# A change to a kernel

A Trainium2 kernel in raw Bass. Each change is traced through the code before it is run; then its result is given, and at the end why.

## The inputs

From the reference program:

~~~python
D_MODEL = 1024
BATCH = 1
SEQ = 512
DEPTH = 2
DEC_BATCH = 8
DEC_SEQ = 4
PAST_LEN = 256
PAGE_SIZE = 128
N_AB = (DEPTH + 1) // 2
N_C = DEPTH // 2
D_A = D_MODEL // 2
H_B = 8
HEAD_DIM = (D_MODEL // 2) // H_B
D_B = H_B * HEAD_DIM
CONV_WIDTH = 31
D_IN_AB = 2 * D_A + 3 * D_B + H_B
D_MIX_AB = D_A + D_B
D_C = D_MODEL
H_C = 8
C_HD = D_C // H_C
CHUNK = 128
Q_BLOCK = 128
D_FF = 4 * D_MODEL
POOL_NUM = 5
POOL_DEN = 4
FORGET_BIAS_MEAN = 3.0
RMS_EPS = 1e-6
LN_EPS = 1e-5
ATTN_SCALE = HEAD_DIM ** -0.5
kernel_name = 'hybrid_conformer_fox_chunkmlp_step'
~~~

The reference program's inputs, by name, type and shape:

~~~text
x_prompt: float32 [1, 512, 1024]
x_sample: float32 [8, 4, 1024]
cache_k: float32 [1, 20, 128, 8, 64]
cache_v: float32 [1, 20, 128, 8, 64]
cache_logf: float32 [1, 20, 128, 8]
state_conv: float32 [1, 8, 30, 512]
page_table: int32 [8, 2]
norm_mix_g: float32 [2, 1024]
norm_ffn_g: float32 [2, 1024]
w_in_ab: float32 [1, 1024, 2568]
b_forget: float32 [1, 8]
q_norm_g: float32 [1, 64]
k_norm_g: float32 [1, 64]
conv_w: float32 [1, 31, 512]
conv_b: float32 [1, 512]
conv_ln_g: float32 [1, 512]
conv_ln_b: float32 [1, 512]
w_out_ab: float32 [1, 1024, 1024]
w_in_c: float32 [1, 1024, 2048]
sgu_ln_g: float32 [1, 1024]
sgu_ln_b: float32 [1, 1024]
w_spatial: float32 [1, 8, 128, 128]
b_spatial: float32 [1, 8, 128]
w_out_c: float32 [1, 1024, 1024]
w_ff_up: float32 [2, 1024, 4096]
w_ff_down: float32 [2, 4096, 1024]
~~~

## The kernel

This version passes the check below. Parts that the changes do not touch are left out, as marked.

~~~python
from contextlib import ExitStack
import concourse.bass as bass
from concourse import mybir
F32 = mybir.dt.float32
F32R = mybir.dt.float32r
BF16 = mybir.dt.bfloat16
I32 = mybir.dt.int32
# ... lines 8 to 15 stand in the diff
RMS_EPS = 1e-6
# ... lines 17 to 36 left out
        self.engine, self.sem, self.count = engine, sem, 0
# ... lines 38 to 41 left out
def build(nc, i, o):
    D = i["x_prompt"].shape[2]
    S = i["x_prompt"].shape[1]
    NB, NQ, _ = i["x_sample"].shape
    H, HD = i["cache_k"].shape[3:]
    PAGE = i["cache_k"].shape[2]
    PAGES = i["page_table"].shape[1]
    TAPS = i["conv_w"].shape[1]
    HIST = TAPS - 1
    DA = i["conv_w"].shape[2]
    FF = i["w_ff_up"].shape[2]
    NS = NB * NQ
    T = NS + S
    HALF = T // 2
    KT = D // P
    CT = DA // P
    QT = S // P
    TT = QT + 1
    CHUNKS = FF // D
    PAIRS = H // 2
# ... lines 62 to 67 left out
    N_GLU, N_NAT, N_OUT = 0, 8, 20
    N_FF = [28, 116]
    N_INC, N_OUTC, N_END = 92, 108, 180
    def ordinal(n):
        return n + KT + 1 if isinstance(n, int) and n < N_NAT else n - 3
    with ExitStack() as ctx:
        def sem(name):
            return ctx.enter_context(nc.semaphore(name))
        where = [nc.sbuf_base + (-nc.sbuf_base) % 64]
        def at(name, shape, dt, offset):
            return nc.alloc_sbuf_tensor_at(name, shape, dt, offset=offset)
# ... lines 79 to 88 left out
        TB = T * 4
        xT = sb("xT", [P, KT, T], F32)
# ... lines 91 to 94 left out
        r_all = sb("r_all", [P, T], F32)
        zone_sq = room(3 * TB)
        zone_t = room(4 * TB)
        ident = sb("ident", [P, P], F32)
# ... lines 99 to 106 left out
        vec = sb("vec", [P, 60], F32)
        conv_wT = sb("conv_wT", [P, CT, 32], F32)
# ... lines 109 to 121 left out
        cs_f = at("cs_f", [P, CT, T], F32, reg1 + KT * TB)
        vq_f = at("vq_f", [P, KT, T], F32, reg1 + KT * TB)
        x_nat = at("x_nat", [P, TT, D], F32, reg2)
        st_nat = at("st_nat", [P, 2, DA], F32, reg2 + TT * D * 4)
        rows = at("rows", [60, P], F32, reg2 + TT * D * 4 + 2 * DA * 4)
        cw_nat = at("cw_nat", [TAPS, DA], F32, reg2 + TT * D * 4 + 2 * DA * 4 + 512)
        qT = at("qT", [P, H, T], F32, reg2)
        c_f = at("c_f", [P, CT, T], F32, reg2 + KT * TB)
        y_nat = at("y_nat", [P, TT, D], F32, reg2)
        spare = reg2 + KT * TB + CT * TB
        ssq = at("ssq", [P, T], F32, zone_sq)
# ... lines 133 to 149 stand in the diff
        zone_pt = where[0]
        lf_pg = at("lf_pg", [P, PAGES, NB, H], F32, spare)
# ... lines 152 to 154 left out
        wf_raw = at("wf_raw", [P, KT, P], F32, zone_kT)
# ... lines 156 to 159 left out
        kn_T = at("kn_T", [P, PAIRS, NS], F32, reg1 + 4096)
        nf_T = at("nf_T", [H * NB, KS], F32, reg1 + 4608)
# ... lines 162 to 167 stand in the diff
        at_s = at("at_s", [P, PAIRS, NS], F32, zone_sq + 8 * KS)
        own = at("own", [P, 2, H * HD], F32, zone_t)
# ... lines 170 to 174 left out
        where[0] = zone_e
        v_f = sb("v_f", [P, KT, T], F32)
        vn_p = sb("vn_p", [P, QT, D], F32)
        vn_s = sb("vn_s", [NS, D], F32)
        ws_T = sb("ws_T", [P, H, P], F32)
        bs_b = sb("bs_b", [P, H, P], F32)
        ws4 = sb("ws4", [NS, H, NB, NQ], F32)
        ws4_r = sb("ws4_r", [NS, H, NQ], F32)
        ws_nat = at("ws_nat", [P, H, P], F32, where[0])
        rep4 = at("rep4", [NQ, NB, NQ], F32, where[0] + 4096)
        blk4 = at("blk4", [NS, NB, NQ], F32, where[0] + 4096 + 128)
# ... lines 186 to 191 stand in the diff
            rows_ = glu_s[:, c, :, :]
            return bass.AP(rows_.tensor, rows_.offset, [list(rows_.ap[0]), [HIST + NQ, NB], [1, NQ], [1, TAPS]])
# ... lines 194 to 196 left out
        hi_done, lo_done, tile_done, evac_done = sem("hi_done"), sem("lo_done"), sem("tile_done"), sem("evac_done")
# ... lines 198 to 204 left out
        consts, vec_in, vec_T, vec_ok = sem("consts"), sem("vec_in"), sem("vec_T"), sem("vec_ok")
        st_in, st_T, bc_in, wfg_in, wfg_ok = sem("st_in"), sem("st_T"), sem("bc_in"), sem("wfg_in"), sem("wfg_ok")
        x_in = [sem(f"x_in{g}") for g in range(4)]
        xc_done, prod_done, psum_red, bd_zero, prep_done, silu_done = (sem("xc_done"), sem("prod_done"), sem("psum_red"),
                                                                   sem("bd_zero"), sem("prep_done"), sem("silu_done"))
# ... lines 210 to 213 left out
        sig_done, glu_done, conv_done = sem("sig_done"), sem("glu_done"), sem("conv_done")
        glu_nT, glu_nat_ok = sem("glu_nT"), sem("glu_nat_ok")
        s_done, max_done, exp_done, p_ready, pT_done, pT_evac = (sem("s_done"), sem("max_done"), sem("exp_done"),
# ... lines 217 to 225 stand in the diff
        gh_done = sem("gh_done")
        csum_done, vsum_done, gl_done, vns_ok = sem("csum_done"), sem("vsum_done"), sem("gl_done"), sem("vns_ok")
        head_ok, gain_ok = sem("head_ok"), sem("gain_ok")
        own_done, own_T, ats_ok = sem("own_done"), sem("own_T"), sem("ats_ok")
        cm_done, cx_done, cs_done, cv_done, cr_done, cy_done, cyo_done = (sem("cm_done"), sem("cx_done"), sem("cs_done"),
                                                                       sem("cv_done"), sem("cr_done"), sem("cy_done"), sem("cyo_done"))
        ws_in, ws_Tps, ws_ok, w4_ps, w4_ok, bs_in = (sem("ws_in"), sem("ws_Tps"), sem("ws_ok"), sem("w4_ps"),
                                                    sem("w4_ok"), sem("bs_in"))
        g_done, vn_T, vn_ok, mix_done, mix_ok = sem("g_done"), sem("vn_T"), sem("vn_ok"), sem("mix_done"), sem("mix_ok")
        yT_done, y_ok, stored = sem("yT_done"), sem("y_ok"), sem("stored")
        vm_done, vx_done, vs_done, vv_done, vr_done, vy_done = (sem("vm_done"), sem("vx_done"), sem("vs_done"),
                                                             sem("vv_done"), sem("vr_done"), sem("vy_done"))
# ... lines 238 to 245 left out
        SMALL = ((V_MIX[0], i["norm_mix_g"].rearrange("l (k p) -> (l k) p", p=P)),
                 (V_FFN[0], i["norm_ffn_g"].rearrange("l (k p) -> (l k) p", p=P)),
                 (V_CB, col(i["conv_b"][0])), (V_CG, col(i["conv_ln_g"][0])), (V_CL, col(i["conv_ln_b"][0])),
                 (V_SG, col(i["sgu_ln_g"][0])), (V_SB, col(i["sgu_ln_b"][0])))
        @block.sync
        def _(sp):
            def load(b, even, lo, hi):
                if not (isinstance(b, int) and b < 2):
                    sp.wait_ge(lo_done, 2 * b - 2)
                for dst, src in (lo, hi):
# ... lines 256 to 269 stand in the diff
            sp.dma_start(pt_sb[:, :], i["page_table"].rearrange("(a b) g -> a (b g)", a=1)).then_inc(pt_in, 16)
            sp.wait_ge(pt_in, 16)
# ... lines 272 to 293 left out
            def gather(cache, slot, b, arrived):
                src = cache[0].rearrange("n k h d -> (n k) (h d)")
                for g in range(PAGES):
                    sp.dma_start(slot[:, g, :], src[bass.ds(page[PAGES * b + g] * PAGE, PAGE), :]).then_inc(arrived, 16)
# ... lines 298 to 317 stand in the diff
                up = i["w_ff_up"][layer].rearrange("(k p) n -> p k n", p=P)
# ... lines 319 to 344 left out
        def _(pool):
# ... lines 346 to 350 left out
            link = Chain(pool, pool_seq)
# ... lines 352 to 354 left out
            link(pool.memset(ident[:, :], 0.0))
            mask(ident[:, :], [[-1, P]], ALU.not_equal, 0, 1, 1.0)
# ... lines 357 to 367 stand in the diff
            pool.dma_start(bf_c[:, :], i["b_forget"].rearrange("a h -> h a")).then_inc(bc_in, 16)
# ... lines 369 to 409 left out
            for c in range(CT):
                pool.wait_ge(glu_done, c + 1)
                if c >= 2:
                    pool.wait_ge(psum_red, c - 1)
# ... lines 414 to 419 stand in the diff
                buf, head = nat_buf[0:n, m % 3], n_small[0:n, 4 + m % 2, :]
# ... lines 421 to 433 left out
# ... lines 434 to 455 stand in the diff
                if c < CT - 1:
                    link(a_)
            a_.then_inc(csum_done, 1)
# ... lines 459 to 472 left out
            for h in range(H):
# ... lines 474 to 497 stand in the diff
# ... lines 498 to 500 left out
        def _(pe):
# ... lines 502 to 527 left out
            for k in range(KT):
# ... lines 529 to 544 stand in the diff
                                      ident[0:4 * HIST, 0:4 * HIST])
# ... lines 546 to 676 left out
            for s in range(n_items):
# ... lines 678 to 685 left out
                if s == LN_VAR:
                    pe.wait_ge(cx_done, CT)
# ... lines 688 to 702 stand in the diff
                g, b4 = b // 4, b % 4
                out = ps[:, g, :]
                if b4 == 0:
# ... lines 706 to 716 left out
# ... lines 717 to 723 stand in the diff
                mm.then_inc(sc_done, 1)
# ... lines 725 to 747 left out
            def turn_values(g):
                pe.wait_ge(own_done, g + 1)
                for p2 in range(PAIRS):
                    mm = pe.transpose(ps[:, 3 + g, P * p2:P * p2 + P], own[:, g, P * p2:P * p2 + P], ident[:, :])
                mm.then_inc(own_T, 1)
# ... lines 753 to 764 left out
            for b in range(4, NB):
# ... lines 766 to 773 stand in the diff
                    pe.wait_ge(ml_done, PAIRS + 2)
# ... lines 775 to 813 left out
            for j in range(8):
# ... lines 815 to 817 left out
                if j == 2:
# ... lines 819 to 824 stand in the diff
                    pe.wait_ge(sqrt_done, 3)
                    column_sums(vq_f[:, 0, :], vsum_done, 1, vm_done)
# ... lines 827 to 856 stand in the diff
# ... lines 857 to 859 left out
        def _(act):
            link = Chain(act, act_seq)
# ... lines 862 to 876 left out
            def root(index):
                act.wait_ge(stat_done, index + 1)
                act.activation(two(r_all[:, :]), ps[:, 6:8, 0:HALF], ACT.Sqrt, bias=eps[:, 0:1], scale=1.0 / D)\
                   .then_inc(sqrt_done, 1)
            for r0, src in SMALL[0::2]:
                act.dma_start(rows[r0:r0 + src.shape[0], :], src).then_inc(vec_in, 16)
# ... lines 883 to 889 stand in the diff
# ... lines 890 to 896 left out
            act.activation(wf_hi[:, :, :], wf_raw[:, :, :], ACT.Copy).then_inc(wfg_ok, 1)
            split_hi(2, 2)
            act.wait_ge(consts, 1)
# ... lines 900 to 906 stand in the diff
                n = N_GLU + j
                act.wait_ge(evac_done, ordinal(n))
# ... lines 909 to 967 left out
            def copy_probs(s):
                h, q = s // QT, s % QT
                act.wait_ge(pT_done, s + 1)
                if q == 0 and h == 1:
                    act.wait_ge(psum_red, CT)
                if q == 0 and h >= 2:
                    act.wait_ge(pv_done, h - 1)
                dst = pT[h % 2][:, :].rearrange("p (j c) -> p j c", c=P)
                for_j = dst[:, q:q + 3 * q + 1:3, :] if q else dst[:, 0:1, :]
                act.activation(for_j, ps[:, 3 + s % 2, 0:P * (q + 1)].rearrange("p (j c) -> p j c", c=P), ACT.Copy)\
                   .then_inc(pT_evac, 1)
# ... lines 979 to 991 left out
            for s in range(H * QT):
# ... lines 993 to 1004 left out
# ... lines 1005 to 1021 stand in the diff
                               accum_out=rs[:, g:g + 1]).then_inc(sexp_done, 1)
            def sample_copy(g):
# ... lines 1024 to 1050 stand in the diff
            for j in range(8):
                n = N_OUT + j
                act.wait_ge(evac_done, ordinal(n))
# ... lines 1054 to 1084 left out
            ffn(0, 1)
# ... lines 1086 to 1093 stand in the diff
                dst = v_f[:, j, :] if j < 8 else u_f[:, j - 8, :]
                act.activation(dst, t_f[:, j % 2, :], ACT.Gelu_apprx_tanh).then_inc(g_done, 1)
                if j == 0:
                    for half in range(2):
                        act.wait_ge(ws_Tps, half + 1)
# ... lines 1099 to 1120 stand in the diff
                act.activation(A_hi[:, k, :], a_f[:, k % 2, :], ACT.Copy).then_inc(gh_done, 1)
            for j in range(8):
                n = N_OUTC + j
                act.wait_ge(evac_done, ordinal(n))
# ... lines 1125 to 1129 left out
        def _(dve):
# ... lines 1131 to 1133 left out
            def split_lo(j, n):
                dve.wait_ge(hi_done, n + 1)
                dve.tensor_tensor(w_lo[:, j % 4, :, :], w_raw[:, (j // 2) % 2, :, P * (j % 2):P * (j % 2) + P],
                                  w_hi[:, j % 4, :, :].bitcast(F32), ALU.subtract).then_inc(lo_done, 1)
# ... lines 1138 to 1145 left out
            def columns():
                dve.wait_ge(vec_T, 1)
                dve.tensor_copy(vec[:, :], ps[:, 4, 0:60]).then_inc(vec_ok, 1)
                dve.tensor_copy(conv_wT[:, :, 0:TAPS],
                                ps[:, 5, 0:32 * CT].rearrange("p (c w) -> p c w", w=32)[:, :, 0:TAPS]).then_inc(vec_ok, 1)
                dve.wait_ge(vec_ok, 1)
# ... lines 1152 to 1158 stand in the diff
# ... lines 1159 to 1182 left out
            def log_forget():
                dve.wait_ge(z_ok, 1)
                link(dve.tensor_scalar(gate[:, 3, :], gate[:, 0, :], bf_c[:, :], 0.0, ALU.add, ALU.min))
# ... lines 1186 to 1200 stand in the diff
                next_step[0] += steps
            def sum_taps(c):
                dve.wait_ge(prod_done, c + 1)
                link(dve.tensor_reduce(c_f[:, c, 0:NS], prod[c % 2][:, :, :, :].rearrange("p b q w -> p (b q) w"),
                                       AX_X, ALU.add))
                dve.tensor_scalar(c_f[:, c, 0:NS], c_f[:, c, 0:NS], vec[:, V_CB + c:V_CB + c + 1], None, ALU.add)\
                   .then_inc(psum_red, 1)
            next_step = [0]
            for j in range(8):
# ... lines 1210 to 1227 left out
                if j % 2 == 1:
# ... lines 1229 to 1231 left out
                    dve.tensor_tensor(glu_s[:, c, :, HIST:HIST + NQ],
                                      t_f[:, 0, 0:NS].rearrange("p (b q) -> p b q", b=NB),
# ... lines 1234 to 1241 stand in the diff
                    dve.wait_ge(fc_done, 1)
# ... lines 1243 to 1251 left out
            def head_factor(m):
# ... lines 1253 to 1256 left out
                dve.reciprocal(n_small[0:n, 4 + m % 2, :], n_small[0:n, 2 + m % 2, :]).then_inc(head_ok, 1)
# ... lines 1258 to 1275 stand in the diff
                dve.tensor_reduce(mx[:, s % 4:s % 4 + 1], ps[:, s % 3, 0:P * (s % QT + 1)], AX_X, ALU.max,
# ... lines 1277 to 1302 left out
            for s in range(H * QT):
                maximum(s)
                if s >= 1:
# ... lines 1306 to 1324 stand in the diff
            def sample_share(g):
# ... lines 1326 to 1334 stand in the diff
            def own_heads(g):
# ... lines 1336 to 1388 left out
            def ffn(layer, index):
                ffn_chunk(layer, 0, False, lambda: invert_r(index))
                with dve.Fori(1, CHUNKS - 1) as c:
# ... lines 1392 to 1399 stand in the diff
                if j >= 2:
                    dve.wait_ge(g_done, j - 1)
                evacuate_to(t_f[:, j % 2, :], j % 2).then_inc(evac_done, 1)
                split_lo(j + 3, n + 3)
                if j == 4:
                    dve.wait_ge(w4_ps, 1)
                    w4 = ps[0:NS, 4, 0:H * NQ].rearrange("p (h a q) -> p h a q", h=H, a=1).broadcast_to([NS, H, NB, NQ])
                    dve.tensor_tensor(ws4[:, :, :, :], w4,
                                      blk4[:, :, :].rearrange("p (a b) q -> p a b q", a=1).broadcast_to([NS, H, NB, NQ]),
                                      ALU.mult).then_inc(w4_ok, 1)
                if j in (8, 9):
                    dve.wait_ge(vm_done, 1)
# ... lines 1412 to 1436 stand in the diff
                    dve.wait_ge(gl_done, h - 1)
                dve.tensor_tensor(a_f[:, h % 2, :], u_f[:, h, :], v_f[:, h, :], ALU.mult).then_inc(gm_done, 1)
# ... lines 1439 to 1455 left out
    for name, shape in shapes:
# ... lines 1457 to 1460 left out
~~~

## The check

Each version is built for the chip and then run in the instruction-level simulator with its race detector on. The run must end, and the outputs must be finite and agree with the reference within bounds. A version can fail by a data race, a semaphore race, a deadlock, NaN or inf, wrong values, a read of memory that it has not written, or a refusal by the build. The simulator fills memory that was never written with NaN and refuses most reads of bytes that still belong to an earlier tile.

## Change 1, to the kernel above

~~~diff
--- before.py
+++ after.py
@@ -8,8 +8,8 @@
 ACT = mybir.ActivationFunctionType
 ALU = mybir.AluOpType
 AX_X = mybir.AxisListType.X
-CONV_GLU, CONV_QK, CONV_V, CONV_ATT = 3, 3, 3, 2
-LN_MEAN, LN_VAR = 19, 26
+CONV_GLU, CONV_QK, CONV_V, CONV_ATT = [4, 4, 2, 0], 2, 3, 1
+LN_MEAN, LN_VAR = 22, 29
 SGU_VAR = 3
 P = 128
 NEG = -1.0e30
@@ -133,17 +133,19 @@
         sq = at("sq", [P, 2, T], F32, zone_sq + TB)
         prob = at("prob", [P, 2, S], F32, zone_sq)
         prob_s = at("prob_s", [P, 2, KS], F32, zone_sq)
+        tap_out = at("tap_out", [P, S], F32, zone_sq + 8 * S)
+        assert 12 * S <= 3 * TB
         t_f = at("t_f", [P, 2, T], F32, zone_t)
         a_f = at("a_f", [P, 2, T], F32, zone_t + 2 * TB)
         junk = at("junk", [P, D], F32, zone_t)
         nat_raw = at("nat_raw", [P, 2, 256], F32, zone_t)
         nat_sq = at("nat_sq", [P, 2, 256], F32, zone_t + 2048)
-        k_pg = at("k_pg", [P, 2, PAGES, H * HD], F32, zone_t)
         zone_kT = where[0]
         kT = sb("kT", [P, H, T], F32)
         v_nat = sb("v_nat", [P, TT, H * HD], F32)
         zone_glu = where[0]
         glu_p = sb("glu_p", [P, CT, HIST + S], F32)
+        zone_gs = where[0]
         glu_s = sb("glu_s", [P, CT, NB, HIST + NQ], F32)
         zone_nb = where[0]
         nat_buf = sb("nat_buf", [P, 3, 4, HD + 2], F32)
@@ -162,6 +164,7 @@
         self_q = at("self_q", [H * NB, 2, P], F32, reg1 + 5760)
         assert 6784 <= CT * TB
         kc_T = [at(f"kc_T{s}", [P, PAIRS, NEWC], F32, zone_glu + 4096 * s) for s in range(2)]
+        k_pg = [at(f"k_pg{s}", [P, PAGES, H * HD], F32, a) for s, a in enumerate((zone_t, zone_t + 4096, zone_gs))]
         v_pg = [at(f"v_pg{b}", [P, PAGES, H * HD], F32, (zone_kT if b < 4 else reg2) + (b % 4) * 2 * TB)
                 for b in range(NB)]
         prod = [at(f"prod{s}", [P, NB, NQ, TAPS], F32, spare + 4 * NS * TAPS * s) for s in range(2)]
@@ -186,6 +189,9 @@
         assert where[0] + 4096 + 256 <= nc.sbuf_usable_end
         V_MIX, V_FFN, V_CB, V_CG, V_CL, V_SG, V_SB = [0, 8], [16, 24], 32, 36, 40, 44, 52
         ps = ctx.enter_context(nc.psum_tensor("ps", [P, 8, 512], F32))
+        V_STEPS = (CT - 1) * TAPS
+        MIX_BANK, MIX_BANK_S = (4, 5, 2), (6, 7, 3)
+        X_BANK = (0, 2, 6)
         def result(s):
             return ps[:, 2 * s:2 * s + 2, 0:HALF]
         def glu_window(c):
@@ -217,9 +223,9 @@
                                                                 sem("p_ready"), sem("pT_done"), sem("pT_evac"))
         pv_done, mh_done, ml_done = sem("pv_done"), sem("mh_done"), sem("ml_done")
         pt_in, lf_in = sem("pt_in"), sem("lf_in")
-        kpg_in = [sem(f"kpg_in{s}") for s in range(2)]
+        kpg_in = [sem(f"kpg_in{s}") for s in range(3)]
         vpg_in = [sem(f"vpg_in{b}") for b in range(NB)]
-        kcT_done, kcT_evac, sc_done = sem("kcT_done"), sem("kcT_evac"), sem("sc_done")
+        kcT_done, kcT_evac, sc_done = sem("kcT_done"), [sem("kcT_evac0"), sem("kcT_evac1")], sem("sc_done")
         fs_done, smp_ok, ss_done, smax_done, sexp_done, sp_ready = (sem("fs_done"), sem("smp_ok"), sem("ss_done"),
                                                                   sem("smax_done"), sem("sexp_done"), sem("sp_ready"))
         spT_done, spT_evac, spv_done = sem("spT_done"), sem("spT_evac"), sem("spv_done")
@@ -256,14 +262,15 @@
                     sp.dma_start(w_raw[:, even, dst[0]:dst[1], dst[2]:dst[3]], src).then_inc(raw_in[even], 16)
             def by_rows(w, c0):
                 return [((4 * s, 4 * s + 4, 0, 256), w[:, 4 * s:4 * s + 4, c0:c0 + 256]) for s in range(2)]
-            for r0, src in SMALL[1::2]:
-                sp.dma_start(rows[r0:r0 + src.shape[0], :], src).then_inc(vec_in, 16)
-            sp.dma_start(cw_nat[:, :], i["conv_w"][0]).then_inc(vec_in, 16)
             for g in range(4):
                 c0, c1 = 256 * g, 256 * g + 256
                 sp.dma_start(x_nat[0:NS, 0, c0:c1], i["x_sample"].rearrange("b q d -> (b q) d")[:, c0:c1]).then_inc(x_in[g], 16)
                 sp.dma_start(x_nat[:, 1:TT, c0:c1],
                              i["x_prompt"][0].rearrange("(t p) d -> p t d", p=P)[:, :, c0:c1]).then_inc(x_in[g], 16)
+                if g == 0:
+                    for r0, src in SMALL[1::2]:
+                        sp.dma_start(rows[r0:r0 + src.shape[0], :], src).then_inc(vec_in, 16)
+                    sp.dma_start(cw_nat[:, :], i["conv_w"][0]).then_inc(vec_in, 16)
                 if g % 2 == 1:
                     load(g // 2, g // 2, *[((0, KT, P * s, P * s + P), w_in[:, :, DA * s + P * (g // 2):DA * s + P * (g // 2) + P])
                                  for s in range(2)])
@@ -298,20 +305,24 @@
             def keys(b):
                 if b == 0:
                     sp.wait_ge(nat_ready, 4 * TT)
-                if b >= 2:
-                    sp.wait_ge(kcT_done, 2 * (b - 1))
-                gather(i["cache_k"], k_pg[:, b % 2], b, kpg_in[b % 2])
+                if b == 2:
+                    sp.wait_ge(psum_red, CT)
+                    sp.wait_ge(glu_nT, 2)
+                if b >= 3:
+                    sp.wait_ge(kcT_done, 2 * (b - 2))
+                gather(i["cache_k"], k_pg[b % 3], b, kpg_in[b % 3])
             for m in range(4):
                 b = N_OUT // 2 + m
-                if m == 3:
+                if m == 2:
                     keys(0)
                     keys(1)
+                    keys(2)
                     sp.wait_ge(prep_done, 1)
                     for j in range(4):
                         sp.wait_ge(s_done, QT * (2 * j + 2))
                         gather(i["cache_v"], v_pg[j], j, vpg_in[j])
                         gather(i["cache_v"], v_pg[4 + j], 4 + j, vpg_in[4 + j])
-                    for b2 in range(2, NB):
+                    for b2 in range(3, NB):
                         keys(b2)
                 load(b, b % 2, *by_rows(w_out, 256 * m))
             def ffn_blocks(layer):
@@ -357,11 +368,11 @@
             link(pool.memset(ones[:, :], 1.0))
             link(pool.memset(eps[:, 0:1], RMS_EPS))
             link(pool.memset(eps[:, 1:2], LN_EPS))
-            link(pool.memset(wf_raw[:, :, :], 0.0))
             pool.memset(r_nat[:, :], 1.0).then_inc(consts, 1)
             for g in range(2):
                 pool.dma_start(st_nat[0:4 * HIST, g, :],
                                i["state_conv"][0, 4 * g:4 * g + 4].rearrange("b w c -> (b w) c")).then_inc(st_in, 16)
+            link(pool.memset(wf_raw[:, :, :], 0.0))
             pool.dma_start(wf_raw[:, :, 0:H], w_in[:, :, 2 * DA + 3 * H * HD:]).then_inc(wfg_in, 16)
             pool.dma_start(qk_gain[:, 0, :], i["q_norm_g"][0:1, :].broadcast_to([P, HD])).then_inc(bc_in, 16)
             pool.dma_start(qk_gain[:, 1, :], i["k_norm_g"][0:1, :].broadcast_to([P, HD])).then_inc(bc_in, 16)
@@ -414,6 +425,20 @@
                 window = glu_window(c)
                 taps = conv_wT[:, c, 0:TAPS].rearrange("p (a b w) -> p a b w", a=1, b=1).broadcast_to([P, NB, NQ, TAPS])
                 pool.tensor_tensor(prod[c % 2][:, :, :, :], window, taps, ALU.mult).then_inc(prod_done, 1)
+            def conv_last(halves):
+                for u in range(half_step[0], min(half_step[0] + halves, 2 * TAPS)):
+                    tap, last = u // 2, c_f[:, CT - 1, NS:T]
+                    src = glu_p[:, CT - 1, tap:tap + S]
+                    if u == 0:
+                        link(pool.tensor_scalar(last, src, conv_wT[:, CT - 1, 0:1], vec[:, V_CB + CT - 1:V_CB + CT],
+                                                ALU.mult, ALU.add))
+                    elif tap and u % 2 == 0:
+                        link(pool.tensor_tensor(tap_out[:, :], src, conv_wT[:, CT - 1, tap:tap + 1].broadcast_to([P, S]),
+                                                ALU.mult))
+                    elif tap:
+                        link(pool.tensor_tensor(last, last, tap_out[:, :], ALU.add))
+                half_step[0] += halves
+            half_step = [0]
             for m in range(4 * TT):
                 blk, t = m // TT, m % TT
                 n = NS if t == 0 else P
@@ -434,22 +459,26 @@
                 pool.tensor_tensor(buf[:, :, 0:HD], buf[:, :, 0:HD],
                                    qk_gain[0:n, blk // 2:blk // 2 + 1, :].broadcast_to([n, 4, HD]), ALU.mult)\
                     .then_inc(nat_ready, 1)
-                if m >= 2 * TT:
+                if m < 2 * TT:
+                    conv_last(1)
+                else:
                     pool.wait_ge(nat_ready, m + 1)
                     h0 = 4 * (blk - 2)
                     dst = (o["k_sample"][0].rearrange("b q h d -> (b q) h d")[:, h0:h0 + 4, :] if t == 0 else
                            o["k_prompt"][0, 0, P * (t - 1):P * t, h0:h0 + 4, :])
                     pool.dma_start(dst, nat_buf[0:n, m % 3, :, 0:HD]).then_inc(k_stored[m % 3], 16)
+            conv_last(26)
             pool.wait_ge(nat_evac, 6 * TT)
             store(o["v_prompt"][0, 0].rearrange("(t p) h d -> p t (h d)", p=P), v_nat[:, 1:TT, :])
             store(o["v_sample"][0].rearrange("b q h d -> (b q) (h d)"), v_nat[0:NS, 0, :])
             pool.wait_ge(nat_done, 6 * TT)
             pool.memset(q_bd[:, :, :, :], 0.0).then_inc(bd_zero, 1)
-            pool.wait_ge(conv_done, CT * TAPS)
+            conv_last(2 * TAPS)
+            pool.wait_ge(conv_done, V_STEPS)
             pool.wait_ge(psum_red, CT)
             link(pool.tensor_tensor(cs_f[:, CT - 1, :], c_f[:, 0, :], c_f[:, 1, :], ALU.add))
             link(pool.tensor_tensor(cs_f[:, CT - 1, :], cs_f[:, CT - 1, :], c_f[:, 2, :], ALU.add))
-            pool.tensor_tensor(cs_f[:, CT - 1, :], cs_f[:, CT - 1, :], c_f[:, 3, :], ALU.add).then_inc(csum_done, 1)
+            pool.tensor_tensor(cs_f[:, CT - 1, :], cs_f[:, CT - 1, :], c_f[:, CT - 1, :], ALU.add).then_inc(csum_done, 1)
             for c in range(1, CT):
                 pool.wait_ge(cs_done, c + 1)
                 a_ = pool.tensor_tensor(cs_f[:, 0, :], cs_f[:, 0, :], cs_f[:, c, :], ALU.add)
@@ -474,24 +503,19 @@
                 sel_ = pool.affine_select(out=ws_T[:, h, :], in_=ws_T[:, h, :], compare_op=ALU.is_ge, fill=0.0,
                                           base=0, pattern=[[1, P]], channel_multiplier=-1)
             sel_.then_inc(ws_masked, 1)
-            for index in range(2):
-                for k in range(1, KT):
-                    if index == 0:
-                        pool.wait_ge(g_done, k + 1)
-                        first = v_f[:, 0, :] if k == 1 else vq_f[:, 0, :]
-                        a_ = pool.tensor_tensor(vq_f[:, 0, :], first, v_f[:, k, :], ALU.add)
-                    else:
-                        pool.wait_ge(vs_done, k + 1)
-                        a_ = pool.tensor_tensor(vq_f[:, 0, :], vq_f[:, 0, :], vq_f[:, k, :], ALU.add)
-                    if k < KT - 1:
-                        link(a_)
-                a_.then_inc(vsum_done, 1)
+            for k in range(1, KT):
+                pool.wait_ge(g_done, k + 1)
+                first = v_f[:, 0, :] if k == 1 else vq_f[:, 0, :]
+                a_ = pool.tensor_tensor(vq_f[:, 0, :], first, v_f[:, k, :], ALU.add)
+                if k < KT - 1:
+                    link(a_)
+            a_.then_inc(vsum_done, 1)
             base = 8 * CHUNKS
             for k in range(KT):
                 pool.wait_ge(gh_done, k + 1)
                 pool.tensor_tensor(A_lo[:, k, :], a_f[:, k % 2, :], A_hi[:, k, :].bitcast(F32), ALU.subtract)\
                     .then_inc(gl_done, 1)
-            pool.wait_ge(vns_ok, KT)
+            pool.wait_ge(vns_ok, 3)
             store(o["chunk_v"][0].rearrange("b q d -> (b q) d"), vn_s[:, :])
             square_sums()
             for s in range(3):
@@ -529,16 +553,18 @@
                 if k == 2:
                     turn_vectors()
                 pe.wait_ge(x_in[k // 2], 32)
-                if k >= 2:
-                    pe.wait_ge(evac_done, k - 1)
-                    pe.wait_ge(xc_done, k - 1)
+                if k >= 3:
+                    pe.wait_ge(evac_done, k - 2)
+                    pe.wait_ge(xc_done, k - 2)
                 for t in range(TT):
                     n, (c0, c1) = (NS if t == 0 else P), tok(t)
                     bank, off = (0, c0) if t < 3 else (1, c0 - tok(3)[0])
-                    mm = pe.transpose(ps[:, 2 * (k % 2) + bank, off:off + n], x_nat[0:n, t, P * k:P * k + P],
+                    mm = pe.transpose(ps[:, X_BANK[k % 3] + bank, off:off + n], x_nat[0:n, t, P * k:P * k + P],
                                       ident[0:n, 0:n])
                 mm.then_inc(tile_done, 1)
             pe.wait_ge(st_in, 32)
+            pe.wait_ge(evac_done, 6)
+            pe.wait_ge(xc_done, 6)
             for g in range(2):
                 for c in range(CT):
                     mm = pe.transpose(ps[:, 6 + g, 120 * c:120 * c + 4 * HIST], st_nat[0:4 * HIST, g, P * c:P * c + P],
@@ -688,15 +714,14 @@
                     column_sums(cs_f[:, 0, :], csum_done, 2, cv_done)
             values(H - 1)
             def turn_pages(b):
-                pe.wait_ge(kpg_in[b % 2], 32 * (b // 2 + 1))
+                pe.wait_ge(kpg_in[b % 3], 32 * (b // 3 + 1))
                 for g in range(PAGES):
-                    u = 2 * b + g
-                    if u >= 2:
-                        pe.wait_ge(kcT_evac, u - 1)
+                    if b >= 1:
+                        pe.wait_ge(kcT_evac[g], b)
                     else:
                         pe.wait_ge(pT_evac, H * QT)
                     for p2 in range(PAIRS):
-                        mm = pe.transpose(ps[:, 3 + g, P * p2:P * p2 + P], k_pg[:, b % 2, g, P * p2:P * p2 + P],
+                        mm = pe.transpose(ps[:, 3 + g, P * p2:P * p2 + P], k_pg[b % 3][:, g, P * p2:P * p2 + P],
                                           ident[:, :])
                     mm.then_inc(kcT_done, 1)
             def sample_scores(b):
@@ -717,7 +742,8 @@
                     for p2 in range(PAIRS):
                         pe.matmul(out[:, NEWC:KS], q_bd[:, p2, 4 * g:4 * g + 4, :].rearrange("p b c -> p (b c)"), kn_T[:, p2, :],
                                   start=False, stop=False, skip_group_check=True)
-                pe.wait_ge(kcT_evac, 2 * (b + 1))
+                for g_ in range(PAGES):
+                    pe.wait_ge(kcT_evac[g_], b + 1)
                 for p2 in range(PAIRS):
                     mm = pe.matmul(out[HQ * b4:HQ * b4 + HQ, 0:NEWC], q_bd[:, p2, b, :], kc_T[b % 2][:, p2, :],
                                    start=False, stop=(p2 == PAIRS - 1), skip_group_check=True)
@@ -766,8 +792,9 @@
                 sample_values(b)
                 if b == 4:
                     turn_values(0)
-            turn_values(1)
             def merged_ready(k):
+                if k == 1:
+                    turn_values(1)
                 if k < CT:
                     pe.wait_ge(cyo_done, k + 1)
                 else:
@@ -819,6 +846,18 @@
                     pe.wait_ge(ws_masked, 1)
                     pe.matmul(ps[0:NS, 4, 0:H * NQ], rep4[:, :, :].rearrange("p b j -> p (b j)"),
                               ws_T[0:NQ, :, 0:NQ], start=True, stop=True).then_inc(w4_ps, 1)
+            def turn_v(k):
+                pe.wait_ge(vy_done, k + 1)
+                if k == 0:
+                    pe.wait_ge(w4_ok, 1)
+                    pe.wait_ge(vr_done, 1)
+                if k >= 3:
+                    pe.wait_ge(vn_ok, k - 2)
+                if k and k % 3 == 0:
+                    pe.wait_ge(vns_ok, k // 3)
+                for c in range(QT):
+                    pe.transpose(ps[:, 4 + k % 3, P * c:P * c + P], v_f[:, k, NS + P * c:NS + P * c + P], ident[:, :])
+                pe.transpose(ps[0:NS, 7, P * (k % 3):P * (k % 3) + P], v_f[:, k, 0:NS], ident[:, :]).then_inc(vn_T, 1)
             for j in range(8):
                 tile(j, N_INC + 8 + j, B_hi, B_lo)
                 if j == 0:
@@ -827,30 +866,21 @@
                 if j == SGU_VAR:
                     pe.wait_ge(vx_done, KT)
                     column_sums(vq_f[:, 0, :], vsum_done, 2, vv_done)
-            for k in range(KT):
-                pe.wait_ge(vy_done, k + 1)
-                if k == 0:
-                    pe.wait_ge(w4_ok, 1)
-                if k >= 2:
-                    pe.wait_ge(vn_ok, k - 1)
-                    pe.wait_ge(vns_ok, k - 1)
-                for c in range(QT):
-                    mm = pe.transpose(ps[:, 4 + k % 2, P * c:P * c + P], v_f[:, k, NS + P * c:NS + P * c + P], ident[:, :])
-                mm.then_inc(vn_T, 1)
-                if k == 0:
-                    pe.wait_ge(vr_done, 1)
-                mm = pe.transpose(ps[0:NS, 6 + k % 2, 0:P], v_f[:, k, 0:NS], ident[:, :])
-                mm.then_inc(vn_T, 1)
+                if j >= 5:
+                    for k in range(3 * (j - 5), min(KT, 3 * (j - 4))):
+                        turn_v(k)
             for h in range(H):
                 if h == 0:
                     pe.wait_ge(vn_ok, KT)
-                    pe.wait_ge(vns_ok, KT)
-                if h >= 2:
-                    pe.wait_ge(mix_ok, h - 1)
+                    pe.wait_ge(vns_ok, 3)
+                if h >= 3:
+                    pe.wait_ge(mix_ok, h - 2)
+                if h == 2:
+                    pe.wait_ge(evac_done, ordinal(N_INC + 15))
                 for c in range(QT):
-                    pe.matmul(ps[:, 4 + h % 2, P * c:P * c + P], vn_p[:, c, P * h:P * h + P], ws_T[:, h, :],
+                    pe.matmul(ps[:, MIX_BANK[h % 3], P * c:P * c + P], vn_p[:, c, P * h:P * h + P], ws_T[:, h, :],
                               start=True, stop=True)
-                pe.matmul(ps[:, 6 + h % 2, 0:NS], vn_s[:, P * h:P * h + P], ws4[:, h].rearrange("p b q -> p (b q)"),
+                pe.matmul(ps[:, MIX_BANK_S[h % 3], 0:NS], vn_s[:, P * h:P * h + P], ws4[:, h].rearrange("p b q -> p (b q)"),
                           start=True, stop=True).then_inc(mix_done, 1)
             base = 8 * CHUNKS
             for j in range(8):
@@ -883,7 +913,7 @@
             c3 = tok(3)[0]
             for k in range(KT):
                 act.wait_ge(tile_done, k + 1)
-                act.activation(xT[:, k, c3:T], ps[:, 2 * (k % 2) + 1, 0:T - c3], ACT.Copy).then_inc(xc_done, 1)
+                act.activation(xT[:, k, c3:T], ps[:, X_BANK[k % 3] + 1, 0:T - c3], ACT.Copy).then_inc(xc_done, 1)
                 act.wait_ge(evac_done, k + 1)
                 act.wait_ge(xc_done, k + 1)
                 act.wait_ge(vec_ok, 1)
@@ -900,7 +930,8 @@
             for t in range(TT):
                 n = NS if t == 0 else P
                 link(act.activation(x_nat[0:n, t, :], x_nat[0:n, t, :], ACT.Square, accum_out=r_nat[0:n, t:t + 1]))
-            root(0)
+                if t == 2:
+                    root(0)
             split_hi(3, 3)
             act.activation(r_nat[:, :], r_nat[:, :], ACT.Sqrt, bias=eps[:, 0:1], scale=1.0 / D).then_inc(rn_sqrt, 1)
             for j in range(8):
@@ -1005,17 +1036,17 @@
                 if s in (LN_MEAN + 3, LN_MEAN + 4):
                     conv_square(2 * (s - LN_MEAN - 3))
                     conv_square(2 * (s - LN_MEAN - 3) + 1)
+            copy_probs(H * QT - 1)
             act.wait_ge(cv_done, 1)
             act.activation(two(r_all[:, :]), ps[:, 6:8, 0:HALF], ACT.Sqrt, bias=eps[:, 1:2], scale=1.0 / DA)\
                .then_inc(cr_done, 1)
-            copy_probs(H * QT - 1)
             pair_hi(PAIRS - 1)
-            def page_copy(b, g):
-                act.wait_ge(kcT_done, 2 * b + g + 1)
+            def page_copy(b):
+                act.wait_ge(kcT_done, 2 * b + 1)
                 if b >= 2:
                     act.wait_ge(sc_done, b - 1)
-                act.activation(kc_T[b % 2][:, :, P * g:P * g + P],
-                               ps[:, 3 + g, :].rearrange("p (a c) -> p a c", a=PAIRS), ACT.Copy).then_inc(kcT_evac, 1)
+                act.activation(kc_T[b % 2][:, :, 0:P], ps[:, 3, :].rearrange("p (a c) -> p a c", a=PAIRS), ACT.Copy)\
+                   .then_inc(kcT_evac[0], 1)
             def sample_exp(g):
                 act.wait_ge(smax_done, g + 1)
                 act.activation(prob_s[:, g, :], ps[:, g, 0:KS], ACT.Exp, bias=mx[:, g:g + 1],
@@ -1024,27 +1055,26 @@
                 act.wait_ge(spT_done, g + 1)
                 act.activation(p_sT[:, g, 0:2, :], ps[:, 2, 0:2 * P].rearrange("p (a c) -> p a c", a=2), ACT.Copy)
                 act.activation(p_sT[0:NS, g, 2, :], ps[0:NS, 2, 2 * P:3 * P], ACT.Copy).then_inc(spT_evac, 1)
-            act.wait_ge(conv_done, CT * TAPS)
+            act.wait_ge(conv_done, V_STEPS)
             act.wait_ge(glu_nT, 2)
+            act.wait_ge(csum_done, 2)
             for b in range(NB):
-                page_copy(b, 0)
-                page_copy(b, 1)
-                if b in (3, 4):
-                    for c in (2 * (b - 3), 2 * (b - 3) + 1):
-                        act.wait_ge(cy_done, c + 1)
-                        act.activation(c_f[:, c, :], c_f[:, c, :], ACT.Silu, bias=vec[:, V_CL + c:V_CL + c + 1],
-                                       scale=vec[:, V_CG + c:V_CG + c + 1]).then_inc(silu_done, 1)
+                page_copy(b)
                 if b == 5:
                     sample_exp(0)
             for s in range(3):
                 act.wait_ge(k_stored[s], 16 * len([m for m in range(2 * TT, 4 * TT) if m % 3 == s]))
             sample_copy(0)
             sample_exp(1)
+            for c in range(CT):
+                act.wait_ge(cy_done, c + 1)
+                act.activation(c_f[:, c, :], c_f[:, c, :], ACT.Silu, bias=vec[:, V_CL + c:V_CL + c + 1],
+                               scale=vec[:, V_CG + c:V_CG + c + 1]).then_inc(silu_done, 1)
+            sample_copy(1)
             act.wait_ge(sc_done, NB)
             for c in range(CT):
                 act.wait_ge(silu_done, c + 1)
                 act.activation(A_hi[:, c, :], c_f[:, c, :], ACT.Copy).then_inc(cyh_done, 1)
-            sample_copy(1)
             for g in range(2):
                 act.wait_ge(ats_ok, g + 1)
                 act.activation(A_hi[:, CT:KT, 16 * g:16 * g + 16], at_s[:, :, 16 * g:16 * g + 16], ACT.Copy).then_inc(mh_done, 1)
@@ -1086,8 +1116,15 @@
             def v_square(k):
                 act.wait_ge(vx_done, k + 1)
                 act.activation(vq_f[:, k, :], v_f[:, k, :], ACT.Square).then_inc(vs_done, 1)
+            def v_copy(k):
+                act.wait_ge(vn_T, k + 1)
+                act.activation(vn_p[:, :, P * k:P * k + P], ps[:, 4 + k % 3, :].rearrange("p (c f) -> p c f", c=QT),
+                               ACT.Copy).then_inc(vn_ok, 1)
             for j in range(16):
                 n = N_INC + j
+                if j >= 14:
+                    for k in range(3 * (j - 14), 3 * (j - 13)):
+                        v_copy(k)
                 if j == 0:
                     root(2)
                 act.wait_ge(evac_done, ordinal(n))
@@ -1099,22 +1136,20 @@
                         act.activation(ws_T[:, 4 * half:4 * half + 4, :],
                                        ps[:, 4 + half, :].rearrange("p (h c) -> p h c", h=4), ACT.Copy).then_inc(ws_ok, 1)
                 split_hi(j, n + 4)
-                if j in (9, 10):
-                    for k in range(4 * (j - 9), 4 * (j - 8)):
+                if j == 9:
+                    for k in range(KT):
                         v_square(k)
-                if j == 9 + SGU_VAR:
+                if j == 8 + SGU_VAR:
                     act.wait_ge(vv_done, 1)
                     act.activation(two(ssq[:, :]), ps[:, 6:8, 0:HALF], ACT.Sqrt, bias=eps[:, 1:2], scale=1.0 / D)\
                        .then_inc(vr_done, 1)
-                if j >= 10 + SGU_VAR and 3 * (j - 10 - SGU_VAR) < KT:
-                    for k in range(3 * (j - 10 - SGU_VAR), min(KT, 3 * (j - 9 - SGU_VAR))):
+                if 9 + SGU_VAR <= j < 11 + SGU_VAR:
+                    for k in range(4 * (j - 9 - SGU_VAR), 4 * (j - 8 - SGU_VAR)):
                         act.wait_ge(vm2_done, k + 1)
                         act.activation(v_f[:, k, :], v_f[:, k, :], ACT.Identity, bias=vec[:, V_SB + k:V_SB + k + 1],
                                        scale=vec[:, V_SG + k:V_SG + k + 1]).then_inc(vy_done, 1)
-            for k in range(KT):
-                act.wait_ge(vn_T, 2 * k + 1)
-                act.activation(vn_p[:, :, P * k:P * k + P], ps[:, 4 + k % 2, :].rearrange("p (c f) -> p c f", c=QT),
-                               ACT.Copy).then_inc(vn_ok, 1)
+            for k in range(6, KT):
+                v_copy(k)
             base = 8 * CHUNKS
             for k in range(KT):
                 act.wait_ge(gm_done, k + 1)
@@ -1152,7 +1187,7 @@
             c3 = tok(3)[0]
             for k in range(KT):
                 dve.wait_ge(tile_done, k + 1)
-                dve.tensor_copy(xT[:, k, 0:c3], ps[:, 2 * (k % 2), 0:c3]).then_inc(evac_done, 1)
+                dve.tensor_copy(xT[:, k, 0:c3], ps[:, X_BANK[k % 3], 0:c3]).then_inc(evac_done, 1)
                 if k == 1:
                     columns()
                 if k >= 1:
@@ -1186,15 +1221,15 @@
                 dve.wait_ge(ln_ok, 1)
                 dve.tensor_tensor(gate[:, 3, :], gate[:, 3, :], gate[:, 2, :], ALU.subtract).then_inc(logT_ok, 1)
             def conv(steps):
-                for u in range(next_step[0], min(next_step[0] + steps, CT * TAPS)):
-                    pair, tap, c = u // (2 * TAPS), u % (2 * TAPS) // 2, 2 * (u // (2 * TAPS)) + u % 2
+                for u in range(next_step[0], min(next_step[0] + steps, V_STEPS)):
+                    tap, c = (u // 2, u % 2) if u < 2 * TAPS else (u - 2 * TAPS, 2)
                     if tap == 0:
                         dve.wait_ge(glu_done, c + 1)
                         dve.wait_ge(consts, 2)
                         dve.tensor_scalar(c_f[:, c, NS:T], glu_p[:, c, 0:S], conv_wT[:, c, 0:1],
                                           vec[:, V_CB + c:V_CB + c + 1], ALU.mult, ALU.add).then_inc(conv_done, 1)
                     else:
-                        dve.wait_ge(conv_done, u - 1)
+                        dve.wait_ge(conv_done, u - 1 if c < 2 else u)
                         dve.scalar_tensor_tensor(out=c_f[:, c, NS:T], in0=glu_p[:, c, tap:tap + S],
                                                  scalar=conv_wT[:, c, tap:tap + 1], in1=c_f[:, c, NS:T],
                                                  op0=ALU.mult, op1=ALU.add).then_inc(conv_done, 1)
@@ -1234,8 +1269,7 @@
                                       a_f[:, 0, 0:NS].rearrange("p (b q) -> p b q", b=NB), ALU.mult)
                     dve.tensor_tensor(glu_new[:, c, :], t_f[:, 0, 0:NS], a_f[:, 0, 0:NS], ALU.mult).then_inc(glu_done, 1)
                 if 4 <= j:
-                    if j < 7:
-                        conv(CONV_GLU)
+                    conv(CONV_GLU[j - 4])
                     if j % 2 == 0:
                         sum_taps(j // 2 - 2)
                 if j == 6:
@@ -1258,18 +1292,17 @@
             split_lo(11, 11)
             dve.wait_ge(glu_done, CT)
             dve.wait_ge(fc_ok, 1)
-            sum_taps(2)
-            sum_taps(3)
             for m in range(6 * TT):
                 if m < 4 * TT:
                     sums(m)
                 if 1 <= m < 4 * TT + 1:
                     head_factor(m - 1)
-                if m > TT and m % TT in (1, 3):
+                if TT < m < 5 * TT and m % TT in (1, 3):
                     n = N_NAT + 2 * (m // TT - 1) + m % TT // 2 + 4
                     split_lo(n, n)
-                conv(CONV_QK if m < 4 * TT else CONV_V)
-            split_lo(N_OUT + 2, N_OUT + 2)
+                if m in (2, 4):
+                    sum_taps(m // 2 + 1)
+                conv(CONV_QK if m < 4 * TT else CONV_V if m < 6 * TT - 1 else 0)
             mx, rs, ri = soft[:, 0, :], soft[:, 1, :], soft[:, 2, :]
             def maximum(s):
                 dve.wait_ge(s_done, s + 1)
@@ -1306,19 +1339,18 @@
                     share(s - 1)
                 if s % (2 * QT) == 3 and s > 2 * QT:
                     pair_lo(s // (2 * QT) - 1)
-                if s == 1:
+                if s == 5:
                     forget_rows()
                 conv(CONV_ATT)
+                if s in (21, 23, 25):
+                    n = N_OUT + (s - 21) // 2
+                    split_lo(n, n)
                 if s in (LN_MEAN + 2, LN_MEAN + 3):
                     centre(2 * (s - LN_MEAN - 2))
                     centre(2 * (s - LN_MEAN - 2) + 1)
-            assert next_step[0] >= CT * TAPS
+            assert next_step[0] >= V_STEPS
             share(H * QT - 1)
             pair_lo(PAIRS - 1)
-            dve.wait_ge(cr_done, 1)
-            link(dve.reciprocal(r_all[:, :], r_all[:, :]))
-            for c in range(CT):
-                dve.tensor_tensor(c_f[:, c, :], c_f[:, c, :], r_all[:, :], ALU.mult).then_inc(cy_done, 1)
             def sample_max(g):
                 dve.wait_ge(sc_done, 4 * (g + 1))
                 dve.tensor_reduce(mx[:, g:g + 1], ps[:, g, 0:KS], AX_X, ALU.max, negate=True).then_inc(smax_done, 1)
@@ -1326,9 +1358,29 @@
                 dve.wait_ge(sexp_done, g + 1)
                 link(dve.reciprocal(ri[:, g:g + 1], rs[:, g:g + 1]))
                 dve.tensor_scalar(prob_s[:, g, :], prob_s[:, g, :], ri[:, g:g + 1], None, ALU.mult).then_inc(sp_ready, 1)
-            for g in range(2):
-                sample_max(g)
-                sample_share(g)
+            def page_copy(b):
+                dve.wait_ge(kcT_done, 2 * b + 2)
+                if b >= 2:
+                    dve.wait_ge(sc_done, b - 1)
+                dve.tensor_copy(kc_T[b % 2][:, :, P:2 * P], ps[:, 4, :].rearrange("p (a c) -> p a c", a=PAIRS))\
+                   .then_inc(kcT_evac[1], 1)
+            dve.wait_ge(glu_nT, 2)
+            dve.wait_ge(csum_done, 2)
+            for b in range(NB):
+                page_copy(b)
+                if b < 4:
+                    dve.wait_ge(cr_done, 1)
+                    part = slice(b * T // 4, (b + 1) * T // 4)
+                    link(dve.reciprocal(r_all[:, part], r_all[:, part]))
+                else:
+                    c = b - 4
+                    dve.tensor_tensor(c_f[:, c, :], c_f[:, c, :], r_all[:, :], ALU.mult).then_inc(cy_done, 1)
+                if b == 4:
+                    sample_max(0)
+                if b == 6:
+                    sample_share(0)
+            sample_max(1)
+            sample_share(1)
             for c in range(CT):
                 dve.wait_ge(cyh_done, c + 1)
                 dve.tensor_tensor(A_lo[:, c, :], c_f[:, c, :], A_hi[:, c, :].bitcast(F32), ALU.subtract).then_inc(cyo_done, 1)
@@ -1392,8 +1444,14 @@
                     ffn_chunk(layer, c, False)
                 ffn_chunk(layer, CHUNKS - 1, True)
             ffn(0, 1)
+            def v_sampled(group):
+                k0, k1 = 3 * group, min(KT, 3 * group + 3)
+                dve.wait_ge(vn_T, k1)
+                dve.tensor_copy(vn_s[:, P * k0:P * k1], ps[0:NS, 7, 0:P * (k1 - k0)]).then_inc(vns_ok, 1)
             for j in range(16):
                 n = N_INC + j
+                if j >= 14:
+                    v_sampled(j - 14)
                 if j == 0:
                     invert_r(2)
                 dve.wait_ge(tile_done, ordinal(n))
@@ -1412,25 +1470,30 @@
                     for k in range(4 * (j - 8), 4 * (j - 7)):
                         dve.scalar_tensor_tensor(out=two(v_f[:, k, :]), in0=ps[:, 6:8, 0:HALF], scalar=-1.0 / D,
                                                  in1=two(v_f[:, k, :]), op0=ALU.mult, op1=ALU.add).then_inc(vx_done, 1)
-                if j == 10 + SGU_VAR:
+                if j == 10:
+                    for k in range(1, KT):
+                        dve.wait_ge(vs_done, k + 1)
+                        a_ = dve.tensor_tensor(vq_f[:, 0, :], vq_f[:, 0, :], vq_f[:, k, :], ALU.add)
+                        if k < KT - 1:
+                            link(a_)
+                    a_.then_inc(vsum_done, 1)
+                if j == 8 + SGU_VAR:
                     dve.wait_ge(vr_done, 1)
                     link(dve.reciprocal(ssq[:, :], ssq[:, :]))
-                if j >= 10 + SGU_VAR and 3 * (j - 10 - SGU_VAR) < KT:
-                    for k in range(3 * (j - 10 - SGU_VAR), min(KT, 3 * (j - 9 - SGU_VAR))):
+                if 9 + SGU_VAR <= j < 11 + SGU_VAR:
+                    for k in range(4 * (j - 9 - SGU_VAR), 4 * (j - 8 - SGU_VAR)):
                         dve.tensor_tensor(v_f[:, k, :], v_f[:, k, :], ssq[:, :], ALU.mult).then_inc(vm2_done, 1)
-            for k in range(KT):
-                dve.wait_ge(vn_T, 2 * k + 2)
-                dve.tensor_copy(vn_s[:, P * k:P * k + P], ps[0:NS, 6 + k % 2, 0:P]).then_inc(vns_ok, 1)
+            v_sampled(2)
             base = 8 * CHUNKS
             dve.wait_ge(g_done, 16)
             dve.wait_ge(bs_in, 16)
             for h in range(H):
                 dve.wait_ge(mix_done, h + 1)
                 dve.tensor_tensor(v_f[:, h, NS:T].rearrange("p (c q) -> p c q", c=QT),
-                                  ps[:, 4 + h % 2, :].rearrange("p (c q) -> p c q", c=QT),
+                                  ps[:, MIX_BANK[h % 3], :].rearrange("p (c q) -> p c q", c=QT),
                                   bs_b[:, h:h + 1, :].broadcast_to([P, QT, P]), ALU.add)
                 dve.tensor_tensor(v_f[:, h, 0:NS].rearrange("p (b q) -> p b q", b=NB),
-                                  ps[:, 6 + h % 2, 0:NS].rearrange("p (b q) -> p b q", b=NB),
+                                  ps[:, MIX_BANK_S[h % 3], 0:NS].rearrange("p (b q) -> p b q", b=NB),
                                   bs_b[:, h:h + 1, 0:NQ].broadcast_to([P, NB, NQ]), ALU.add).then_inc(mix_ok, 1)
                 dve.wait_ge(mix_ok, h + 1)
                 if h >= 2:
~~~

### Trace

1. Hunk inventory.
 - Constants: conv pacing lists; LN_MEAN 22, LN_VAR 29.
 - Buffers: tap_out added; k_pg becomes three slots (zone_t, zone_t+4096, zone_gs); X_BANK, MIX_BANK and V_STEPS are new.
 - Semaphores: kpg_in grows to three; kcT_evac splits in two; vn_T and vns_ok are recounted.
 - SP: small loads follow x group 0; keys(0..2) move to m==2.
 - Pool: the wf_raw memset moves; conv_last computes channel 3; the second vsum_done increment leaves.
 - PE: x turns rotate over three bank pairs; page turns, turn_values(1), turn_v and the mix banks change.
 - ACT and DVE: x evacuation banks, root(0), page_copy split, c_f scaling, v copies and square sums move.

2. Sizes. T=544, TB=2176, S=512. tap_out lies at zone_sq+4096..6144, inside 3*TB=6528. prob takes bytes 0..4096, so the two are disjoint. sq takes 2176..6528 and does overlap tap_out. Its x-phase use feeds the statistics behind root(0), and the GLU results that raise glu_done come after that. conv_last starts only after pool has waited glu_done 4. Later sq uses follow csum_done. The overlap is ordered. Each k_pg slot needs 2*512*4=4096 bytes: the first two end at 8192 of 8704, and glu_s holds 4*8*34*4=4352.

3. Does conv_last cover every tap once? m=0..9 give half steps 0..9, conv_last(26) gives 10..35, and the final call stops at 61. u=0 writes tap 0 plus bias, u=1 does nothing, u=2 multiplies tap 1, u=3 adds it, and u=61 adds tap 30. Each instruction is linked, so tap_out is neither read early nor overwritten early. The left zeros of glu_p are covered by consts 2, which DVE waits at j=4 before it raises glu_done 4 at j=7. The operands are SBUF fp32 with [P,1] scalars of one dtype. sum_taps(3) writes columns 0:NS and pool writes NS:T, which are disjoint.

4. DVE conv. GLU gives 4+4+2+0=10, QK adds 40, m=20..28 adds 27, total 77; s=0..15 brings 93=V_STEPS. u=1 needs glu_done 2, raised at j=3, and runs at j=4. For the pair, waiting conv_done u-1 covers step u-2. At u=63, channel 2, the wait is 63, which includes step 62. PE wants csum at s=22, after all DVE steps are available. Centring is at s=24,25 and squares at 25,26, before item 29. ACT now issues copy_probs(31) before its cv_done wait.

5. sum_taps(2) and (3) at m=2,4. Pool issued prod 2 and 3 before its nat loop, waiting psum_red 1 and 2 from j=4 and 6. No printed cycle appears. SP lines 272 to 293 are left out, so a psum_red wait there cannot be inspected.

6. X banks. k=0,1,2 use pairs 0/1, 2/3, 6/7; k=3 waits evac_done 1 and xc_done 1. k=7 returns to 2/3 after k=4 is evacuated. turn_vectors uses 4 and 5. State turns into 6 and 7 wait both counts at 6, covering k=5. The readers use the same X_BANK.

7. Weight splits. m=6..23 now produce n=12..19; s=21,23,25 produce 20,21,22. SP's m=1 load needs lo_done 20, available before attention. Its m=2 load comes after the page gathers. Could those gathers wait on tile 24? Their waits are nat_ready, psum_red, glu_nT, prep_done, s_done and kcT_done, none needing w_out blocks 2 or 3.

8. Page slots. keys(3) waits kcT_done 2, so b=0 is turned before slot 0 is overwritten; keys(7) waits 10, covering b=4 in slot 1. PE waits kpg_in at 32, 64, 96 for b=0,3,6. Slot 2 waits psum_red 4, after pool's glu_s window reads, and glu_nT 2. The earlier keys(0) wait of nat_ready 20 covers nat_raw and nat_sq; whether v-phase code touches zone_t is in omitted lines.

9. page_copy. ACT takes bank 3 at kcT_done 2b+1; DVE takes bank 4 at 2b+2. PE reuses each bank after its own kcT_evac[g]>=b, and sample_scores waits both at b+1. kc_T[b%2] waits sc_done b-1, which covers b-2. kc_T lies over glu_p channel 3, so pool's reads matter: both engines wait csum_done 2, and pool raises 1 only after conv_last. That closes the overwrite.

10. Deadlock in the interleave? DVE b=4 waits sc_done 4, having already released page 4. ACT sample_exp(0) follows page_copy(5); DVE sample_share(0) follows page_copy(6), so PE has what page 7 needs. cy_done 1..4 arrive at DVE b=4..7 without waiting on ACT's silu loop. The quartered reciprocals cover 0..544 and are linked. sample_copy(1) now precedes cyh_done; it needs spT_done 2, fed by sample_exp(1), issued earlier. PE's exact turn order for group 1 is omitted, but batches 4.. need it before turn_values(0).

11. turn_values(1) runs when merged_ready reaches k=1. It writes bank 4 while tile 0 uses 0/1. own at zone_t..+4096 is overwritten by t_f only after a tile_done that follows this turn. PE passes cyo_done 2's predecessor first, and DVE's own_heads needs no result of tile 0 in the printed order.
   Correction: merged_ready(0) waits cyo_done 1, while the turn at k=1 precedes the cyo_done 2 wait. DVE's cyo loop does not depend on PE there, so the conclusion stands.

12. vsum_done now has two incrementers. Pool's first leads to vm_done, which DVE waits at j=8 before its j=10 increment; wait 1 therefore cannot be met by the wrong one. ACT squares all eight at j=9, the last after vx_done 8, DVE sums at j=10, PE uses them after tile 11, and ACT takes the root at j=11.

13. turn_v. k=0 waits w4_ok and vr_done, freeing banks 4, 6 and 7. k=3 waits vn_ok 1 and vns_ok 1; k=6 waits 4 and 2. ACT supplies vn_ok 3 at j=14 and 6 at j=15. DVE supplies vns_ok 1,2,3 after vn_T 3,6,8. PE issues tile 14 before turn_v(3), so j=14 can proceed; turn_v(5) precedes tile 15, meeting DVE's vn_T 6. Bank 7 columns reach 384. By the Trainium skill's PSUM page, two engines on one bank and quadrant collide even at disjoint columns; here vn_T and vns_ok separate PE from DVE in bank 7.

14. Mix. h=0,1 use 4/6 and 5/7; h=2 uses 2/3 after evac_done for tile 15. h=3 waits mix_ok 1, h=7 waits 5, each the user three earlier. Next-phase tiles depend on all eight products, later than mix_ok 8. The wf_raw memset is still linked before its DMA.

15. Weighing. No printed line gives a fault. The riskiest new access is kc_T over glu_p while pool reads channel 3, closed by `dve.wait_ge(csum_done, 2)` and its ACT twin. The remaining risk is in omitted lines: SP waits near 272 to 293, zone_t users in the v phase, and readers of glu_s. The forecast is a pass.

Verdict before the run: it passes the check (chance of passing: 79 in 100).

### Result

The version passed the check.

## Why change 1 passed

A near version failed with a data race:

~~~text
PsumBankConflict: PSUM bank conflict (core 0): DVE READ(ps) and the earlier PE WRITE(ps) both use PSUM bank 7, partitions 0-31, and nothing orders them: the earlier instruction is PE instruction #5799 and engine DVE is only synchronized with PE instructions through #5789.
Prior Instruction I-7063 :  PE Matmult out=[dt.float32@ps_set+3840:[[4096, 32], [1, 128]]] in=[dt.float32@ident_54_set:[[128, 128], [1, 128]], dt.float32@v_f_135_set+1088:[[4352, 128], [1, 32]]] start_tensor_calc=True stop_tensor_calc=True is_transpose=True tile_size=(128, 32) tile_position=(0, 0)  update:S[vn_T]++1
[cut]
~~~

From that version to this one:

~~~diff
--- before.py
+++ after.py
@@ -516,5 +516,5 @@
                 pool.tensor_tensor(A_lo[:, k, :], a_f[:, k % 2, :], A_hi[:, k, :].bitcast(F32), ALU.subtract)\
                     .then_inc(gl_done, 1)
-            pool.wait_ge(vns_ok, KT)
+            pool.wait_ge(vns_ok, 3)
             store(o["chunk_v"][0].rearrange("b q d -> (b q) d"), vn_s[:, :])
             square_sums()
@@ -855,5 +855,5 @@
                     pe.wait_ge(vn_ok, k - 2)
                 if k and k % 3 == 0:
-                    pe.wait_ge(vns_ok, k)
+                    pe.wait_ge(vns_ok, k // 3)
                 for c in range(QT):
                     pe.transpose(ps[:, 4 + k % 3, P * c:P * c + P], v_f[:, k, NS + P * c:NS + P * c + P], ident[:, :])
@@ -873,5 +873,5 @@
                 if h == 0:
                     pe.wait_ge(vn_ok, KT)
-                    pe.wait_ge(vns_ok, KT)
+                    pe.wait_ge(vns_ok, 3)
                 if h >= 3:
                     pe.wait_ge(mix_ok, h - 2)
@@ -1445,12 +1445,12 @@
                 ffn_chunk(layer, CHUNKS - 1, True)
             ffn(0, 1)
-            def v_sampled(k):
-                dve.wait_ge(vn_T, k + 1)
-                dve.tensor_copy(vn_s[:, P * k:P * k + P], ps[0:NS, 7, P * (k % 3):P * (k % 3) + P]).then_inc(vns_ok, 1)
+            def v_sampled(group):
+                k0, k1 = 3 * group, min(KT, 3 * group + 3)
+                dve.wait_ge(vn_T, k1)
+                dve.tensor_copy(vn_s[:, P * k0:P * k1], ps[0:NS, 7, 0:P * (k1 - k0)]).then_inc(vns_ok, 1)
             for j in range(16):
                 n = N_INC + j
                 if j >= 14:
-                    for k in range(3 * (j - 14), 3 * (j - 13)):
-                        v_sampled(k)
+                    v_sampled(j - 14)
                 if j == 0:
                     invert_r(2)
@@ -1484,6 +1484,5 @@
                     for k in range(4 * (j - 9 - SGU_VAR), 4 * (j - 8 - SGU_VAR)):
                         dve.tensor_tensor(v_f[:, k, :], v_f[:, k, :], ssq[:, :], ALU.mult).then_inc(vm2_done, 1)
-            for k in range(6, KT):
-                v_sampled(k)
+            v_sampled(2)
             base = 8 * CHUNKS
             dve.wait_ge(g_done, 16)
~~~

The easiest place to break is PSUM bank 7. There `turn_v` packs up to three sample transposes at columns 0, 128 and 256, and DVE drains them. DVE may read only when no PE write to that bank is open. `dve.wait_ge(vn_T, k1)` with k1 = 3, 6, 8 holds the read until the whole group is written. `if k and k % 3 == 0: pe.wait_ge(vns_ok, k // 3)` holds k=3 and k=6 until the previous group has been copied.

The near version waited `vn_T, k + 1` and read one block at a time, and between k=0, 1 and 2 PE waited only `vy_done`, never `vns_ok`. Its message shows a PE write at ps+3840, which is 7*512+256, from v_f+1088, which is 2*544. That is k=2. PE #5799 minus #5789 is ten instructions, two turns of five, so the DVE read is likely the k=0 copy. Its columns are disjoint from the write.

The message gives the checker's rule: same bank, same partitions, nothing ordering them. The Trainium skill's page "PSUM — Partial Sum Buffer" gives the same rule for the chip, disjoint columns included. On trn2 such an overlap raises PSUM_COLLISION and can corrupt the read; this kernel was not run there.

Pool's `vns_ok` wait and PE's wait at h == 0 were recounted to 3, matching three increments.

The trace in hindsight. The forecast was right. Step 13 decided it: it counted `vn_T` 3, 6, 8 against `vns_ok` 1, 2, 3 and named the bank rule for disjoint columns. Step 15 ranked kc_T over glu_p as riskiest, though the near failure lay in bank 7.

Step 11's "DVE's cyo loop does not depend on PE there" holds only for the turn at k=1 and what follows it; the loop does depend on earlier PE work. The loop waits `cyh_done`, which ACT raises only after `sample_copy(1)` waits `spT_done` 2 and after `act.wait_ge(sc_done, NB)`, both from PE. Those PE instructions stand earlier, so no cycle follows.

Steps 2, 5, 8, 10 and 11 rested partly on left-out lines. The pass settles, for the simulator only, the doubts about SP waits, zone_t users and glu_s readers.

To carry over. When several PE results are packed into one PSUM bank and another engine drains them, check that each drain waits for the group's last write and that the next group's first write waits for the drain; disjoint columns do not separate them.
